# A change to a kernel

A Trainium2 kernel in raw Bass. Each change is traced through the code before it is run; then its result is given, and at the end why.

## The inputs

From the reference program:

~~~python
D_MODEL = 1024
BATCH = 1
SEQ = 1024
DEPTH = 1
DEC_BATCH = 8
DEC_SEQ = 1
PAST_LEN = 2048
PAGE_SIZE = 128
NSA_HEADS = 8
NSA_KV_HEADS = 2
NSA_GROUP = NSA_HEADS // NSA_KV_HEADS
HEAD_DIM = 64
ROPE_DIM = HEAD_DIM // 4
ROPE_THETA = 500000.0
CMP_BLOCK = 32
CMP_STRIDE = 16
SEL_BLOCK = 64
SEL_TOPN = 16
WINDOW = 512
Q_BLOCK = 128
FORCE_BONUS = 1000.0
N_NSA_ROWS = 4
DN_HEADS = 4
DN_HEAD_DIM = 128
DN_WIDTH = DN_HEADS * DN_HEAD_DIM
DN_CONV = 4
DN_CHUNK = 64
N_GROUPS = 4
EXPERTS_PER_GROUP = 8
N_EXPERTS = N_GROUPS * EXPERTS_PER_GROUP
TOP_K = 2
D_EXPERT = 512
MOE_BLOCK = 128
EPS = 1e-6
NSA_Q_COLS = NSA_HEADS * HEAD_DIM
NSA_KV_COLS = NSA_KV_HEADS * HEAD_DIM
SPLIT_SIZES = (NSA_Q_COLS,) + (NSA_KV_COLS,) * 6 + (NSA_HEADS * 3, 3 * DN_WIDTH, DN_HEADS, DN_HEADS, DN_WIDTH, D_MODEL, D_MODEL)
IN_COLS = sum(SPLIT_SIZES)
kernel_name = 'hybrid_nsa_gdn_hmoe_step'
~~~

The reference program's inputs, by name, type and shape:

~~~text
x_prompt: float32 [1, 1024, 1024]
x_sample: float32 [8, 1, 1024]
cache_nsa: float32 [1, 160, 128, 4, 2, 64]
page_table: int32 [8, 16]
state_win: float32 [1, 8, 512, 2, 2, 64]
state_dn_conv: float32 [1, 8, 3, 1536]
state_dn_S: float32 [1, 8, 4, 128, 128]
norm_mix: float32 [1, 1024]
w_in: float32 [1, 1024, 5408]
q_norm: float32 [1, 64]
k_norm: float32 [1, 3, 64]
cmp_pos: float32 [1, 2, 32, 64]
w_cmp: float32 [1, 2, 32, 64, 64]
dn_conv_w: float32 [1, 4, 1536]
dn_A_log: float32 [1, 4]
dn_dt_bias: float32 [1, 4]
dn_norm: float32 [1, 128]
w_proj_a: float32 [1, 512, 1024]
w_proj_b: float32 [1, 512, 1024]
w_out: float32 [1, 1024, 1024]
norm_ffn: float32 [1, 1024]
w_router_g: float32 [1, 1024, 4]
b_router_g: float32 [1, 4]
w_router_e: float32 [1, 1024, 32]
b_router_e: float32 [1, 32]
w_gate: float32 [1, 32, 1024, 512]
w_up: float32 [1, 32, 1024, 512]
w_down: float32 [1, 32, 512, 1024]
~~~

## The kernel

This version passes the check below. Parts that the changes do not touch are left out, as marked.

~~~python
from contextlib import ExitStack
import numpy as np
import concourse.bass as bass
from concourse import mybir
F32 = mybir.dt.float32
I32 = mybir.dt.int32
ALU = mybir.AluOpType
ACT = mybir.ActivationFunctionType
AX = mybir.AxisListType
P = 128
D = 1024
KD = D // P
TP = 1024
TS = 8
TT = TP + TS
NT = TP // P
PAST = 2048
# ... lines 18 to 20 left out
NH, NKV, HD = 8, 2, 64
ROT = 8
DH, DD = 4, 128
DW = DH * DD
NE, NG, EPG = 32, 4, 8
# ... lines 26 to 35 left out
QKV0, AB0, Z0, MA0, MB0 = 1304, 2840, 2848, 3360, 4384
RAB, RZ, RW = 1304, 1312, 1824
def constants():
    cols, where, at = [], {}, 0
# ... lines 40 to 89 left out
    def at(self, name, offset, shape, dt=F32):
        self.n += 1
        return self.nc.alloc_sbuf_tensor_at(f"{name}_{self.n}", shape, dt, offset=offset)
# ... lines 93 to 96 left out
        def sem(name):
            self.made.append(self.nc.alloc_semaphore(prefix + name))
            return self.made[-1]
# ... lines 100 to 104 left out
class Region:
    def __init__(self, L, start, end):
        self.L, self.start, self.end = L, start, end
    def __call__(self, name, shape, dt=F32):
        size = int(np.prod(shape[1:])) * (2 if dt == mybir.dt.bfloat16 else 4)
        r = self.L.at(name, self.start, shape, dt)
        self.start += (size + 31) // 32 * 32
        assert self.start <= self.end, (name, self.start, self.end)
        return r
BASE = 16512
A_HT = BASE
A_CONST = A_HT + KD * TT * 4
A_OB = A_CONST + ((CONST.shape[1] * 4 + 31) // 32) * 32
A_R = A_OB + DH * TT * 4
A_RS = A_R + NT * RW * 4
A_DN = A_RS + RW * 4
A_OA = A_DN + 12 * TT * 4
A_FREE = A_OA + DH * TT * 4
# ... lines 123 to 127 left out
A_W = A_R + (NT + 1) * D * 4
A_SMALL = A_END - 4096
A_OS = A_SMALL - 2048
def block_norm(nc, L, PS, C, x_p, x_s, gain, hT):
    ctx = ExitStack()
    with ctx:
        sem = L.signals.named("")
        x_loaded = [sem(f"n_x_loaded{i}") for i in range(3)]
        gain_loaded, squares_done, rs_ready, xn_ready, tp_done, ht_done, dve_step = map(
            sem, ("n_gain_loaded", "n_squares_done", "n_rs_ready", "n_xn_ready", "n_tp_done", "n_ht_done", "n_dve_step"))
        x = L.at("x", A_R, [P, 3, D])
        junk = L.at("junk", A_R + 12288, [P, D])
        xn = L.at("xn", A_R + 16384, [P, 2, D])
        ss = L.at("ss", A_R + 24576, [P, 16])
        rs = L.at("rs", A_R + 24576 + 64, [P, 16])
        g = L.at("gain", A_R + 24576 + 128, [P, KD])
        rows = [P] * NT + [TS]
# ... lines 145 to 199 left out
        self.engine, self.semaphore, self.n = engine, semaphore, 0
# ... lines 201 to 204 left out
def block_project(nc, L, PS, C, w_in, hT, R, Rs, dnT, state_conv, conv_w, A_log, dt_bias, q_norm, k_norm, state_win, ab_p, ab_s,
                  out_conv_p, out_conv_s, kv_p, kv_s, win_p, win_s):
    NC = 12
    NR = 4 + 3 * TS
    ctx = ExitStack()
    with ctx:
        sem = L.signals.named("p_")
        w_loaded = [sem(f"w_loaded{i}") for i in range(2)]
        mm_done, act_copied = sem("mm"), sem("act_copied")
        rows_loaded, rows_tp, tail_tp, tail_copied, conv_done, silu_done, sq_done, sum_done, sum_copied, root_done, bcast_done, unit_done = map(
            sem, ("rows_loaded", "rows_tp", "tail_tp", "tail_copied", "conv", "silu", "sq", "sum", "sum_copied", "root", "bcast", "unit"))
        par_loaded, gain_loaded, act_step, dve_step, qsq_done, qss_done, mean_done, r_done, gain_ready, x_done, xg_done, rope_done, stored = map(
            sem, ("par_loaded", "gain_loaded", "act_step", "dve_step", "qsq", "qss", "mean", "r", "gain", "x", "xg", "rope", "stored"))
        w = [L.at("w0", A_OB, [P, KD, 512]), L.at("w1", A_OA, [P, KD, 512])]
        wv = w_in.rearrange("(k p) n -> p k n", p=P)
        F = Region(L, A_FREE, A_END - 512)
        acc = F("conv_acc", [P, 2, TT])
        rows = L.at("conv_rows", A_FREE, [NR, NC * P])
# ... lines 223 to 226 left out
        ss, mean, r = (F("q_" + n, [P, NT + 1, 12]) for n in ("ss", "mean", "r"))
        par, y, z = F("decay_par", [P, 8]), F("decay_y", [P, NT, 4]), F("decay_z", [P, NT, 4])
        taps = F("conv_taps", [P, NC, NR])
        sq = F("q_sq", [P, 2, 12, HD])
# ... lines 231 to 235 left out
        for c, (pieces, at) in enumerate(loads):
# ... lines 237 to 255 left out
        Z = 6
# ... lines 257 to 304 left out
                    ins = nc.tensor.transpose(PS[4][:, c * NR:(c + 1) * NR], rows[0:NR, c * P:(c + 1) * P], C["ident"][0:NR, 0:NR])
# ... lines 306 to 311 left out
                    ins = nc.tensor.transpose(PS[7][0:3 + TS, x * P:(x + 1) * P], dnT[:, 4 * j + x, TP - 3:TT], C["ident"])
# ... lines 313 to 329 left out
                        ins = nc.tensor.matmul(out[:, t * P:(t + 1) * P], rn[:, k:k + 1].to_broadcast([P, P]), C["ident"], start=True, stop=True)
                else:
                    ins = nc.tensor.matmul(out[:, 0:TS], rn[0:TS, 64 + c:65 + c].to_broadcast([TS, P]), C["ident"][0:TS, 0:TS], start=True, stop=True)
# ... lines 333 to 503 left out
def block_delta(nc, L, PS, C, dnT, ab, S_out):
    ctx = ExitStack()
    with ctx:
        sem = L.signals.named("g_")
# ... lines 508 to 510 left out
        first_tp, wT_done, wT_copied, vnew_done, vnew_copied, o_done, qs_scaled, s_done, s_ready = map(
# ... lines 512 to 517 left out
        B = [t("B0", H4), t("B1", H4)]
# ... lines 519 to 537 left out
        def _(pe):
# ... lines 539 to 545 left out
            def rows(c):
                if c >= 2:
                    pe.wait_ge(vnew_copied, c - 1)
                    pe.wait_ge(qs_scaled, c - 1)
                for h in heads:
                    nc.tensor.transpose(PS[0][:, hs[h]], dnT[:, 4 + h, tok(c)], C["ident"])
                for h in heads:
                    ins = nc.tensor.transpose(PS[1][:, hs[h]], dnT[:, 8 + h, tok(c)], C["ident"])
                ins.then_inc(rows_tp, 1)
# ... lines 555 to 567 left out
                    ins = nc.tensor.transpose(PS[3][:, hs[h]], Bf[:, h, :], C["ident"])
# ... lines 569 to 656 left out
                    ins = nc.gpsimd.tensor_tensor(TU[c % 2][:, half, 0], bc2(C["ident"]), Bf[:, 2 * half:2 * half + 2, :], ALU.subtract)
# ... lines 658 to 701 left out
                    ins = nc.vector.scalar_tensor_tensor(TU[i][:, half, 1], v4(PS[3])[:, 2 * half:2 * half + 2, :], -1.0, bc2(C["ident"]), ALU.mult, ALU.add)
# ... lines 703 to 737 left out
        def _(act):
            def exps(c, d):
# ... lines 740 to 745 left out
                Dm, bias, scale = ((D1, gcol[i], -1.0), (D2, ngcol[i], 1.0))[d]
# ... lines 747 to 782 left out
def block_delta_sample(nc, L, PS, C, state_S, dnT, ab_s, Os, S_out):
    ctx = ExitStack()
    with ctx:
        sem = L.signals.named("e_")
        S_loaded = sem("S_loaded")
        S_stored = [sem("S_stored0"), sem("S_stored1")]
        diag_done, row_done, row_ready, kS_done, v_ready, vdiag_done, vb_done, T1_done, S_ready, o_done, o_copied, otp_done, dve_step = map(
# ... lines 790 to 816 left out
                nc.gpsimd.tensor_tensor(rdiag[:, i], C["ident"][0:TS, 0:TS].unsqueeze(1).to_broadcast([TS, DH, TS]),
                                        ab_s[0:TS, 0, 4 * i:4 * i + 4].unsqueeze(2).to_broadcast([TS, DH, TS]), ALU.mult).then_inc(diag_done, 1)
# ... lines 819 to 822 left out
                nc.gpsimd.tensor_tensor(diag[:, b % 2], C["ident"].unsqueeze(1).to_broadcast([P, DH, P]),
                                        vn[:, :, b].unsqueeze(2).to_broadcast([P, DH, P]), ALU.mult).then_inc(vdiag_done, 1)
# ... lines 825 to 848 left out
                ins = nc.tensor.transpose(PS[4][0:TS, h * P:(h + 1) * P], oT[:, h, :], C["ident"])
# ... lines 850 to 879 left out
def block_gate_compress(nc, L, PS, C, dnT, Os, R, Rs, dn_norm, obT, gates_p, gates_s, qT, kT, cmp_pos, w_cmp, cpos, kv_cmp):
    ctx = ExitStack()
    with ctx:
        sem = L.signals.named("h_")
        gain_loaded, silu_done, zg_done, sq_done, ss_done, mean_done, r_done, y_done, y_tp_done, ob_copied, dve_step = map(
            sem, ("gain", "silu", "zg", "sq", "ss", "mean", "r", "y", "y_tp", "ob_copied", "dve_step"))
        qk_tp_done, q_copied, k_copied = map(sem, ("qk_tp", "q_copied", "k_copied"))
        pos_loaded, pos_tp, pos_copied, w_loaded, half_done, x_copied, kv_done, c_done, c_copied, twin_ready = map(
            sem, ("pos_loaded", "pos_tp", "pos_copied", "w_loaded", "half", "x_copied", "kv", "c", "c_copied", "twin"))
        Wg = L.at("h_wg", A_OA, [P, 2, 16, 2, 64])
        T = Region(L, A_FREE, A_OS)
        sq, y, gain = T("h_sq", [P, 2, DH, P]), T("h_y", [P, 2, DH, P]), T("h_gain", [P, P])
        ss, mean, r = (T("h_" + s, [P, NT + 1, DH]) for s in ("ss", "mean", "r"))
# ... lines 893 to 938 left out
            nc.vector.tensor_tensor(twin[:, :], C["ident"][:, 0:64], C["ident"][:, 64:P], ALU.add).then_inc(twin_ready, 1)
# ... lines 940 to 971 left out
        def _(pe):
# ... lines 973 to 976 left out
                    ins = nc.tensor.transpose(PS[2 * (c % 2)][:, j * P:j * P + n], x[:, j * P:(j + 1) * P], C["ident"][0:n, 0:n])
# ... lines 978 to 981 left out
                    ins = nc.tensor.transpose(PS[2 * (c % 2) + 1][:, j * P:j * P + n], x[:, at:at + P], C["ident"][0:n, 0:n])
                ins.then_inc(qk_tp_done, 1)
            pe.wait_ge(pos_loaded, 32)
            nc.tensor.transpose(PS[6][:, 0:32], pos[:, :], C["ident"][0:32, 0:32]).then_inc(pos_tp, 1)
            pe.wait_ge(w_loaded, 128)
            pe.wait_ge(k_copied, NT + 1)
            for i in range(2):
                for l in range(16):
                    for g in range(2):
                        rows = slice(64 * g, 64 * g + 64)
# ... lines 992 to 995 left out
            for i in range(2):
                for l in range(16):
                    for a in range(2):
                        rows = slice(64 * a, 64 * a + 64)
# ... lines 1000 to 1010 left out
                    ins = nc.tensor.transpose(PS[c % 2][:, h * P:h * P + n], y[0:n, c % 2, h, :], C["ident"][0:n, 0:n])
# ... lines 1012 to 1028 left out
def block_cmp_norm(nc, L, PS, C, k_gain, n, B, kc, kcT, base, end, bank=0):
    ctx = ExitStack()
    with ctx:
        sem = L.signals.named(f"r{B}_")
        loaded, mean_done, r_done, k_ready, tp_done, copied, dve_step = map(sem, ("loaded", "mean", "r", "k_ready", "tp", "copied", "dve_step"))
        T = Region(L, base, end)
        gain = T("r_gain", [P, HD])
        sq = T("r_sq", [P, 2 * B, HD])
        mean, r = T("r_mean", [P, 2 * B]), T("r_r", [P, 2 * B])
# ... lines 1038 to 1075 left out
                nc.tensor.transpose(PS[bank + s % 2][:, 0:n], kc[:, s, :], C["ident"][0:n, 0:n]).then_inc(tp_done, 1)
def block_attend_prompt(nc, L, PS, C, qT, kT, kcT, kv_cmp, R, gates, oaT):
# ... lines 1078 to 1080 left out
    with ctx:
        sem = L.signals.named("a_")
        s_done, max_done, exp_done, sc_ready, tp_done, act_pt, dve_pt, pv_done, fin_done, o_done, dve_step, pool_step = map(
            sem, ("s", "max", "exp", "sc", "tp", "act_pt", "dve_pt", "pv", "fin", "o", "dve_step", "pool_step"))
        T = Region(L, A_MID - 2 * TT * 4, A_OA)
# ... lines 1086 to 1111 left out
        def at(i, branch, k):
            return (CMP, SEL + k * P, WINB + (k - window(i)) * P)[branch]
# ... lines 1114 to 1137 left out
        def _(pe):
            def score(u, k):
# ... lines 1140 to 1142 left out
                for piece in seg[k]:
# ... lines 1144 to 1146 left out
                    for part in piece:
# ... lines 1148 to 1157 left out
                        for g in range(2):
                            rows = slice(64 * g, 64 * g + 64)
# ... lines 1160 to 1163 left out
                                ins = nc.tensor.matmul(s[:, g, c:c + cols], C["ident"], mask, start=False, stop=(m == len(masks) - 1))
                    ins.then_inc(s_done, 1)
                    n += 1
            def turn(f):
# ... lines 1168 to 1181 left out
                        ins = nc.tensor.transpose(bank[0:keys, x * P:(x + 1) * P], Pb[u % 2][:, g, at:at + keys], C["ident"])
                ins.then_inc(tp_done, 1)
# ... lines 1184 to 1211 left out
        def copy_quad(engine, f):
            u, k, n, quad = stream[f]
            engine.wait_ge(tp_done, f + 1)
# ... lines 1215 to 1230 left out
        def _(dve):
# ... lines 1232 to 1250 left out
            def scales(u):
                i, j = units[u]
                dve.wait_ge(exp_done, piece_base[u + 1])
                if u >= 2:
                    dve.wait_ge(tp_done, last_of_unit[u - 2] + 1)
# ... lines 1256 to 1264 left out
            def finish(u):
# ... lines 1266 to 1268 left out
                if u >= 2:
                    dve.wait_ge(o_done, u - 1)
# ... lines 1271 to 1286 left out
        def _(pool):
            for u, (i, j) in enumerate(units):
# ... lines 1289 to 1292 left out
                nc.gpsimd.tensor_tensor(o, o, t[:, 2 * P:3 * P], ALU.add).then_inc(o_done, 1)
        @block.scalar
        def _(act):
            def exps(u, k):
# ... lines 1297 to 1299 left out
                if u >= 2:
                    act.wait_ge(tp_done, last_of_unit[u - 2] + 1)
                    act.wait_ge(sc_ready, u - 1)
                seen = 0
                for piece in seg[k]:
# ... lines 1305 to 1308 left out
                    for part in piece:
                        branch, a, k0, tiles, col = part
                        c0, c, w, o = stat(branch, 0), stat(branch, a), width(part), at(i, branch, k0)
                        for g in range(2):
                            ins = nc.scalar.activation(Pb[u % 2][:, g, o:o + w], S[n % 2][:, g, col:col + w], ACT.Exp,
                                                       bias=nmax[:, u % 2, c0 + g:c0 + g + 1], accum_out=total[:, u % 2, c + g:c + g + 1])
# ... lines 1315 to 1325 left out
def block_window_keys(nc, L, PS, C, state_win, page_table, qT, kT, gates_s, qbd, snew, g64, pages, sw):
    ctx = ExitStack()
    with ctx:
        sem = L.signals.named("w_")
        zeroed, qbd_ready, loaded, other_loaded, tp_done, act_copied, dve_copied, s_done, new_done = map(
            sem, ("zeroed", "qbd", "loaded", "other_loaded", "tp", "act_copied", "dve_copied", "s", "new"))
# ... lines 1332 to 1335 left out
        def _(sp):
            for b in range(TS):
                sp.dma_start(kw[:, b], state_win[b, :, 0:P].rearrange("(t p) c -> p t c", p=P)).then_inc(loaded, 16)
            sp.dma_start(pages[:, :], page_table.rearrange("(a b) n -> a (b n)", a=1)).then_inc(other_loaded, 16)
            sp.dma_start(g64[:, :], gates_s[:, :].rearrange("b (h i) -> b h i", i=3)).then_inc(other_loaded, 16)
            sp.wait_ge(other_loaded, 32)
        @block.gpsimd
        def _(pool):
            nc.gpsimd.memset(qbd[:, :, :], 0.0).then_inc(zeroed, 1)
            pool.wait_ge(zeroed, 1)
# ... lines 1346 to 1350 left out
        def _(pe):
            pe.wait_ge(loaded, 16 * TS)
            for b in range(TS):
# ... lines 1354 to 1356 left out
                    ins = nc.tensor.transpose(PS[b % 4][:, t * P:(t + 1) * P], kw[:, b, t, :], C["ident"])
                ins.then_inc(tp_done, 1)
# ... lines 1359 to 1366 left out
        def _(act):
            for b in range(0, TS, 2):
                act.wait_ge(tp_done, b + 1)
                nc.scalar.copy(kwT[:, b, :], PS[b % 4]).then_inc(act_copied, 1)
        @block.vector
        def _(dve):
            for b in range(1, TS, 2):
                dve.wait_ge(tp_done, b + 1)
                nc.vector.tensor_copy(kwT[:, b, :], PS[b % 4]).then_inc(dve_copied, 1)
            dve.wait_ge(s_done, 1)
            nc.vector.tensor_copy(snew[:, :], PS[5][0:64, 0:2]).then_inc(new_done, 1)
# ... lines 1378 to 1380 left out
def block_cache_keys(nc, L, PS, C, cache, pages, w_cmp, cpos, qbd, kcs, vcs):
    HP = NPAGE // 2
    ctx = ExitStack()
    with ctx:
        sem = L.signals.named("k_")
        loaded = [sem(f"loaded{i}") for i in range(3)]
        twin_ready, w_loaded, tp_done, act_copied, dve_copied, half_done, x_act, x_dve, s_done, kv_done, c_copied = map(
            sem, ("twin", "w_loaded", "tp", "act_copied", "dve_copied", "half", "x_act", "x_dve", "s", "kv", "c_copied"))
        X_ = Region(L, A_R, A_RS)
        W = X_("k_w", [P, 2, 8, 2, 64])
# ... lines 1391 to 1393 left out
        Y = Region(L, A_DN + 36864, A_OA - 2080)
        X = Y("k_X", [P, 4, P])
# ... lines 1396 to 1399 left out
        def copies(engine, parity, done):
            def copy(b, n):
                half, q = n // 6, n % 6
                engine.wait_ge(tp_done, QS * b + n + 1)
                src = PS[4 + n % 2]
                put = nc.scalar.copy if parity == 0 else nc.vector.tensor_copy
                at = 1024 * half + 512 * (q % 2)
                if b >= 2:
                    engine.wait_ge(half_done if q < 4 else s_done, b - 1)
                if q < 4:
                    s = src.rearrange("p (h q t) -> p t q h", q=8, t=2)
                    for g in range(2):
                        for t in range(2):
                            ins = put(T2[b % 2][64 * t:64 * t + 64, q // 2, g, :, at // 16:at // 16 + 32], s[64 * g:64 * g + 64, t])
                else:
                    ins = put(T3[b % 2][:, at:at + 512], src)
                ins.then_inc(done, 1)
            def halves(b):
# ... lines 1418 to 1421 left out
                if parity == 0:
                    nc.scalar.copy(X[64:P, :, 0:NCS], v[64:P, :, 1:NCS + 1]).then_inc(x_act, 1)
                else:
                    nc.vector.tensor_copy(X[0:64, :, 0:NCS], v[0:64, :, 0:NCS]).then_inc(x_dve, 1)
            def sums(b):
                engine.wait_ge(kv_done, b + 1)
                nc.vector.tensor_tensor(kcs[0:NCS, b, :], PS[7][0:NCS, 0:P], cpos[0:NCS, 0, :], ALU.add).then_inc(c_copied, 1)
                nc.vector.tensor_tensor(vcs[0:NCS, b, :], PS[7][0:NCS, P:2 * P], cpos[0:NCS, 1, :], ALU.add).then_inc(c_copied, 1)
# ... lines 1430 to 1442 left out
        def _(sp):
            for s, (b, half) in enumerate(steps):
                if s >= 3:
                    sp.wait_ge(tp_done, 6 * (s - 2))
                for p in range(HP):
                    page = sp.value_load(pages[0:1, NPAGE * b + HP * half + p:NPAGE * b + HP * half + p + 1], min_val=0, max_val=cache.shape[0] - 1)
                    sp.dma_start(stage[s % 3][:, p], cache[bass.ds(page, 1), :, 0:3 * P].rearrange("a t (i c) -> (a t) i c", c=P)).then_inc(loaded[s % 3], 16)
        @block.tensor
        def _(pe):
            def turn(b, n):
# ... lines 1453 to 1460 left out
                    ins = nc.tensor.transpose(PS[4 + n % 2][:, k * P:(k + 1) * P], stage[s % 3][:, 4 * (q % 2) + k, q // 2, :], C["ident"])
                ins.then_inc(tp_done, 1)
            def compress(b, c):
                i, g = c // 2, c % 2
                if c == 0:
                    pe.wait_ge(act_copied, QS // 2 * (b + 1))
                    pe.wait_ge(dve_copied, QS // 2 * (b + 1))
                    if b == 0:
                        pe.wait_ge(w_loaded, 128)
# ... lines 1470 to 1477 left out
            def scores(b, c):
                ins = nc.tensor.matmul(PS[c][0:64, :], qbd[:, b, :], T3[b % 2][:, 512 * c:512 * c + 512], start=(b == 0), stop=(b == TS - 1))
# ... lines 1480 to 1496 left out
                        if n < 4:
                            compress(b - 1, n)
                        elif n < 8:
                            scores(b - 1, n - 4)
                        elif n == 8:
                            join(b - 1)
        @block.vector
# ... lines 1504 to 1510 stand in the diff
        v_loaded, pool_v_loaded, act_v_loaded, vw_loaded = map(sem, ("v_loaded", "pool_v_loaded", "act_v_loaded", "vw_loaded"))
        c_done, grouped, g_copied, imp_done, ct_done, ct_copied, pd_done, pd_copied, pt_done, act_pt, dve_pt, o_done = map(
            sem, ("c", "grouped", "g_copied", "imp", "ct", "ct_copied", "pd", "pd_copied", "pt", "act_pt", "dve_pt", "o"))
        max_done, exp_done, p_ready, pg_ready, dve_step, pd_ready, o_copied, otp_done = map(
            sem, ("max", "exp", "p_ready", "pg_ready", "dve_step", "pd_ready", "o_copied", "otp"))
        X = Region(L, A_R, A_RS)
        v_lo = X("b_vlo", [P, 4, NPAGE, P])
        ss = X("b_ss", [64, PAST + 1])
# ... lines 1519 to 1523 left out
        v_hi = L.at("b_vhi", A_DN, [P, 4, NPAGE, P])
        vw_lo = L.at("b_vwlo", A_DN + 32768, [P, TS - 1, WIN // P, P])
# ... lines 1526 to 1529 left out
        def load_values(queue, first, end, loaded):
            for n in range(first, end):
                b, p = n // NPAGE, n % NPAGE
                v = v_lo[:, b] if b < 4 else v_hi[:, b - 4]
                page = queue.value_load(pages[0:1, n:n + 1], min_val=0, max_val=cache.shape[0] - 1)
                queue.dma_start(v[:, p, :], cache[bass.ds(page, 1), :, 3 * P:4 * P].rearrange("a t c -> (a t) c")).then_inc(loaded, 16)
        SP_END, POOL_END, ACT_MID, ACT_END = 46, 93, 101, TS * NPAGE
        @block.sync
        def _(sp):
            load_values(sp, 0, SP_END, v_loaded)
# ... lines 1540 to 1545 stand in the diff
        @block.tensor
        def _(pe):
            for b in range(TS):
                ins = nc.tensor.matmul(PS[6][0:64, 0:NCS], qbd[:, b, :], kcsT[:, b, 0:NCS], start=(b == 0), stop=(b == TS - 1))
            ins.then_inc(c_done, 1)
            pe.wait_ge(p_ready, 1)
            nc.tensor.matmul(PS[5][0:NCS, 0:64], pc[:, 0:NCS], C["group"][0:64, :], start=True, stop=True).then_inc(grouped, 1)
            pe.wait_ge(pg_ready, 1)
            nc.tensor.transpose(PS[7][0:NCS, 0:64], pcg[:, 0:NCS], C["ident"][0:64, 0:64]).then_inc(ct_done, 1)
# ... lines 1555 to 1557 left out
            for h in range(2):
                for t in range(8):
                    k = 8 * h + t
                    ins = nc.tensor.transpose(PS[4 + h][:, t * 64:(t + 1) * 64], ss[:, k * P:(k + 1) * P], C["ident"][0:64, 0:64])
                ins.then_inc(pt_done, 1)
            for t in range(NW):
                ins = nc.tensor.transpose(PS[0][:, t * 64:(t + 1) * 64], sw[:, t * P:(t + 1) * P], C["ident"][0:64, 0:64])
# ... lines 1565 to 1574 left out
            for half in range(2):
# ... lines 1576 to 1591 left out
                ins.then_inc(o_done, 1)
            pe.wait_ge(o_copied, 2)
            for b in range(TS):
                ins = nc.tensor.transpose(PS[3][:, 8 * b:8 * b + 8], osb[:, b, :], C["ident"][0:NH, 0:NH])
            ins.then_inc(otp_done, 1)
        @block.scalar
        def _(act):
            act.wait_ge(max_done, 1)
            nc.scalar.activation(pc[:, 0:NCS], PS[6][0:64, 0:NCS], ACT.Exp, bias=st[:, 0:1], accum_out=st[:, 1:2]).then_inc(exp_done, 1)
            act.wait_ge(grouped, 1)
            nc.scalar.copy(pgT[0:NCS, :], PS[5][0:NCS, 0:64]).then_inc(g_copied, 1)
            act.wait_ge(ct_done, 1)
            nc.scalar.copy(pcT[0:NCS, :], PS[7][0:NCS, 0:64]).then_inc(ct_copied, 1)
            act.wait_ge(max_done, 2)
            nc.scalar.activation(sw[:, 1:WIN + 1], sw[:, 1:WIN + 1], ACT.Exp, bias=st[:, 4:5], accum_out=st[:, 6:7]).then_inc(exp_done, 1)
            load_values(act, POOL_END, ACT_MID, act_v_loaded)
            act.wait_ge(max_done, 3)
            nc.scalar.activation(ss[:, :], ss[:, :], ACT.Exp, bias=st[:, 3:4], accum_out=st[:, 5:6]).then_inc(exp_done, 1)
            act.wait_ge(pt_done, 1)
            nc.scalar.copy(PT[:, 0:8, :], PS[4][:, :].rearrange("p (t r) -> p t r", r=64)).then_inc(act_pt, 1)
            load_values(act, ACT_MID, ACT_END, act_v_loaded)
        @block.vector
        def _(dve):
# ... lines 1615 to 1617 left out
            nc.vector.tensor_reduce(st[:, 4:5], sw[:, 1:WIN + 1], AX.X, ALU.max, negate=True).then_inc(max_done, 1)
# ... lines 1619 to 1622 left out
            nc.vector.tensor_scalar(pcg[:, 0:NCS], pc[:, 0:NCS], g64[:, 0:1], None, ALU.mult).then_inc(pg_ready, 1)
# ... lines 1624 to 1630 left out
            nc.vector.tensor_tensor(ss[:, 0:PAST].rearrange("r (s k) -> r s k", k=64), PS[8][0:64, 0:PAST].rearrange("r (s k) -> r s k", k=64),
                                    msk[:, 0:NSEL - 1].unsqueeze(2).to_broadcast([64, NSEL - 1, 64]), ALU.add)
            step(nc.vector.tensor_tensor(ss[:, PAST:PAST + 1], snew[:, 0:1], msk[:, NSEL - 1:NSEL], ALU.add))
            nc.vector.tensor_reduce(st[:, 3:4], ss[:, :], AX.X, ALU.max, negate=True).then_inc(max_done, 1)
            dve.wait_ge(exp_done, 3)
            step(nc.vector.reciprocal(st[:, 8:10], st[:, 5:7]))
            step(nc.vector.tensor_tensor(st[:, 10:12], st[:, 8:10], g64[:, 1:3], ALU.mult))
            nc.vector.memset(sw[:, 0:1], 0.0)
            step(nc.vector.tensor_scalar(ss[:, :], ss[:, :], st[:, 10:11], None, ALU.mult))
            step(nc.vector.tensor_scalar(sw[:, 1:WIN + 1], sw[:, 1:WIN + 1], st[:, 11:12], None, ALU.mult))
            nc.vector.tensor_scalar(pdd[:, 0, :], C["ident"][0:64, 0:64], ss[:, PAST:PAST + 1], None, ALU.mult).then_inc(pd_ready, 1)
            nc.vector.tensor_scalar(pdd[:, 1, :], C["ident"][0:64, 0:64], sw[:, WIN:WIN + 1], None, ALU.mult).then_inc(pd_ready, 1)
# ... lines 1643 to 1647 left out
            nc.vector.tensor_copy(pd[:, :, :], PS[6][0:TS, 0:P].rearrange("b (i r) -> b i r", r=64)).then_inc(pd_copied, 1)
            for i in range(2):
                dve.wait_ge(o_done, i + 1)
                for q in range(4):
                    ins = nc.vector.tensor_copy(osb[:, 4 * i + q, :], PS[1 + i][32 * q:32 * q + NH, 0:P])
                ins.then_inc(o_copied, 1)
            dve.wait_ge(otp_done, 1)
# ... lines 1655 to 1685 stand in the diff
                q, c = m // 2, 128 * (m % 2)
                if m % 2 == 0 and t0 == 0:
                    pe.wait_ge(g_loaded[q % 3], 32 * (q // 3 + 1))
                b = 4 * (u % 2)
                if u >= 2:
                    pe.wait_ge(t_done, 2 * (u - 1))
                for i in range(2):
                    for k in range(KD):
                        ins = nc.tensor.matmul(PS[b + i][:, 0:n], wg[q % 3][:, k, i, c:c + P], hT[:, k, t0:t0 + n], start=(k == 0), stop=(k == KD - 1))
                if u == 0:
                    pe.wait_ge(wab_loaded, 48)
                for i, (w, o) in enumerate(((wa, oaT), (wb, obT))):
                    for k in range(4):
                        ins = nc.tensor.matmul(PS[b + 2 + i][:, 0:n], w[:, k, m * P:(m + 1) * P], o[:, k, t0:t0 + n], start=(k == 0), stop=(k == 3))
                ins.then_inc(mm_done, 1)
        @block.scalar
        def _(act):
            for u, (m, t0, n) in enumerate(units):
                act.wait_ge(mm_done, u + 1)
# ... lines 1705 to 1709 left out
        def _(dve):
            for u, (m, t0, n) in enumerate(units):
                for i in range(2):
                    dve.wait_ge(sig_done, 2 * u + i + 1)
                    nc.vector.tensor_tensor(sg[u % 2][:, i, 0:n], sg[u % 2][:, i, 0:n], PS[4 * (u % 2) + 2 + i][:, 0:n], ALU.mult).then_inc(t_done, 1)
        @block.gpsimd
        def _(pool):
# ... lines 1717 to 1742 stand in the diff
            n = tiles[t][1]
            sp.wait_ge(h2_done, t + 1)
            sp.dma_start(h2_rows[t * P:t * P + n, :], h2[0:n, t % 2, :]).then_inc(h2_stored[t % 2], 16)
        @block.sync
        def _(sp):
            for t, n in tiles:
                if t >= 2:
                    sp.wait_ge(x1_done, t - 1)
# ... lines 1751 to 1758 stand in the diff
                    sp.dma_start(bias[:, NG:NG + NE], b_re.unsqueeze(0).to_broadcast([P, NE])).then_inc(small_loaded, 16)
                if t >= 1:
                    store(sp, t - 1)
            store(sp, NT)
            sp.wait_ge(h2_stored[0], 16 * 5)
            sp.wait_ge(h2_stored[1], 16 * 4)
            sp.wait_ge(zeroed, 1)
            sp.dma_start(h2_rows[TT:TT + 1, :], zrow[:, :]).then_inc(zero_stored, 16)
            sp.wait_ge(zero_stored, 16)
        @block.tensor
        def _(pe):
            def project(t, n):
                if t >= 2:
# ... lines 1772 to 1797 stand in the diff
            nc.vector.memset(zrow[:, :], 0.0).then_inc(zeroed, 1)
            nc.vector.memset(logits[:, NT, :], 0.0).then_inc(zeroed, 1)
# ... lines 1800 to 1819 stand in the diff
        @block.scalar
        def _(act):
            for t, n in tiles:
# ... lines 1823 to 1840 stand in the diff
                pool.wait_ge(mean_done, t + 1)
                nc.gpsimd.tensor_tensor(r[0:n, t:t + 1], mean[0:n, t:t + 1], C["mhalf"][0:n, 0:1], ALU.pow).then_inc(r_done, 1)
                pool.wait_ge(xn_done, t + 1)
                nc.gpsimd.tensor_tensor(h2[0:n, t % 2, :], h2[0:n, t % 2, :], gain[0:n, :], ALU.mult).then_inc(h2_done, 1)
def expert_weights(L, w_gate, w_up, w_down):
    sem = L.signals.named("f_")
    gu_loaded, d_loaded = ([sem(n + str(i)) for i in range(2)] for n in ("gu_loaded", "d_loaded"))
    W = [L.at(f"f_W{i}", A_W + 49152 * i, [P, 3 * 4096]) for i in range(2)]
    wg, wu = ([w[:, o:o + 4096].rearrange("p (k n) -> p k n", k=KD) for w in W] for o in (0, 4096))
    wd = [w[:, 8192:12288].rearrange("p (k n) -> p k n", k=4) for w in W]
    source = lambda w, e: w.rearrange("e (k p) n -> e p k n", p=P)[bass.ds(e, 1)].rearrange("a p k n -> (a p) k n")
    def load_gate_and_up(queue, par, e):
        for dst, w in ((wg[par], w_gate), (wu[par], w_up)):
            queue.dma_start(dst, source(w, e)).then_inc(gu_loaded[par], 16)
    def load_down(queue, par, e):
        queue.dma_start(wd[par], source(w_down, e)).then_inc(d_loaded[par], 16)
    return wg, wu, wd, gu_loaded, d_loaded, load_gate_and_up, load_down
def block_route(nc, L, PS, C, logits, weight, tokens, slot_weight, blocks, weights):
# ... lines 1859 to 1861 left out
    with ctx:
        sem = L.signals.named("t_")
        step_sem, exp_in, exp_done, a_ready, rank_done, iota_done, iota_ready, hot_ready, table_done = map(
            sem, ("step", "exp_in", "exp", "a_ready", "rank", "iota", "iota_ready", "hot_ready", "table"))
        load_gate_and_up, load_down = weights[5:]
        Y = Region(L, A_HT, A_CONST)
# ... lines 1868 to 1875 left out
        before = Y("t_before", [P, NT1 + 1, NE])
# ... lines 1877 to 1883 left out
        Z = Region(L, A_W + 49152, A_OA)
# ... lines 1885 to 1889 left out
        def _(dve):
# ... lines 1891 to 1905 left out
            V.tensor_tensor(ga[:, :, :], g, b3(mx[:, :, :], NG), ALU.subtract).then_inc(exp_in, 1)
# ... lines 1907 to 1978 left out
        def _(act):
            act.wait_ge(iota_done, 1)
            nc.scalar.copy(iota[:, :], PS[2][:, 0:P]).then_inc(iota_ready, 1)
# ... lines 1982 to 1999 left out
def block_experts(nc, L, PS, C, weights, h2_rows, tokens, slot_weight, blocks, y_p, y_s):
    ctx = ExitStack()
    with ctx:
        sem = L.signals.named("f_")
        counts_opened = sem("counts_opened")
        wg, wu, wd, gu_loaded, d_loaded, load_gate_and_up, load_down = weights
# ... lines 2006 to 2009 left out
        T = Region(L, A_HT, A_CONST)
# ... lines 2011 to 2065 left out
        def _(pool):
# ... lines 2067 to 2073 left out
            def gather_next(par, u, u_next, b):
                pool.wait_ge(tp_done[1 - par], u_next)
# ... lines 2076 to 2098 left out
        def _(pe):
            def transpose_rows(par, u):
                pe.wait_ge(x_loaded[par], 16 * u)
                for k in range(KD):
                    ins = nc.tensor.transpose(PS[k // 4][:, (k % 4) * P:(k % 4 + 1) * P], x[par][:, k * P:(k + 1) * P], C["ident"])
                ins.then_inc(tp_done[par], 1)
# ... lines 2105 to 2125 left out
                    ins = nc.tensor.transpose(PS[4][:, k * P:(k + 1) * P], a[:, k * P:(k + 1) * P], C["ident"])
# ... lines 2127 to 2130 left out
        def _(act):
            def copy_rows(par, u):
                act.wait_ge(tp_done[par], u + 1)
                nc.scalar.copy(xT[par][:, 0:4, :], PS[0][:, :].rearrange("p (k n) -> p k n", k=4)).then_inc(xT_act[par], 1)
# ... lines 2135 to 2146 left out
        def _(dve):
            def copy_rows(par, u):
                dve.wait_ge(tp_done[par], u + 1)
# ... lines 2150 to 2164 left out
def load_constants(nc, L, table):
    t = L.at("constants", A_CONST, [P, CONST.shape[1]])
    with nc.semaphore("constants_loaded") as loaded, nc.Block() as block:
# ... lines 2168 to 2172 left out
def build(nc, I, O):
    L = Layout(nc)
    whole = nc.alloc_psum_tensor("psum", [P, 4096], F32)
    PS = [whole[:, 512 * i:512 * i + 512] for i in range(8)] + [whole[:, :]]
    C = load_constants(nc, L, I["shape_constants"])
    hT = L.at("hT", A_HT, [P, KD, TT])
    R = L.at("R", A_R, [P, NT, RW])
    Rs = L.at("Rs", A_RS, [TS, RW])
    block_norm(nc, L, PS, C, I["x_prompt"], I["x_sample"], I["norm_mix"][0], hT)
    dnT = L.at("dnT", A_DN, [P, 12, TT])
    ab_p = L.at("ab_p", A_END - 512, [P, NT, 8])
    ab_s = L.at("ab_s", A_END - 256, [TS, 1, 8])
    rows = lambda ap: ap.rearrange("b t i g d -> b t (i g d)")
    block_project(nc, L, PS, C, I["w_in"][0], hT, R, Rs, dnT, I["state_dn_conv"][0], I["dn_conv_w"][0], I["dn_A_log"][0], I["dn_dt_bias"][0],
                  I["q_norm"][0], I["k_norm"][0], rows(I["state_win"][0]), ab_p, ab_s, O["conv_prompt"][0, 0], O["conv_sample"][0],
                  rows(O["kv_prompt"][0])[0], rows(O["kv_sample"][0])[:, 0], rows(O["win_prompt"][0])[0], rows(O["win_sample"][0]))
    obT = L.at("obT", A_OB, [P, DH, TT])
    Os = L.at("Os", A_OS, [TS, DW])
    block_delta(nc, L, PS, C, dnT, ab_p, O["S_prompt"][0, 0])
    block_delta_sample(nc, L, PS, C, I["state_dn_S"][0], dnT, ab_s, Os, O["S_sample"][0])
    L.signals.renew()
    S = Region(L, A_SMALL, A_END)
# ... lines 2195 to 2197 left out
    oaT = L.at("oaT", A_OA, [P, 4, TT])
    block_gate_compress(nc, L, PS, C, dnT, Os, R, Rs, I["dn_norm"][0], obT, gates_p, gates_s, qT, kT, I["cmp_pos"][0], I["w_cmp"][0], cpos, kv_cmp)
    block_cmp_norm(nc, L, PS, C, I["k_norm"][0, 2], NCP, 1, kv_cmp[0:NCP, 0:1, :], kcT, A_FREE, A_SMALL)
    block_attend_prompt(nc, L, PS, C, qT, kT, kcT, kv_cmp, R, gates_p, oaT)
    L.signals.renew()
    Z = Region(L, A_FREE, A_SMALL)
    kcs, vcs, kcsT, qbd = Z("kcs", [P, TS, P]), Z("vcs", [P, TS, P]), Z("kcsT", [P, TS, P]), Z("qbd", [P, TS, 64])
# ... lines 2205 to 2226 stand in the diff
_INS = ["x_prompt", "x_sample", "cache_nsa", "page_table", "state_win", "state_dn_conv", "state_dn_S",
        "norm_mix", "w_in", "q_norm", "k_norm", "cmp_pos", "w_cmp", "dn_conv_w", "dn_A_log", "dn_dt_bias", "dn_norm",
        "w_proj_a", "w_proj_b", "w_out", "norm_ffn", "w_router_g", "b_router_g", "w_router_e", "b_router_e",
        "w_gate", "w_up", "w_down"]
_OUTS = [("y_prompt", (1, TP, D)), ("y_sample", (TS, 1, D)), ("kv_prompt", (1, 1, TP, 4, NKV, HD)), ("kv_sample", (1, TS, 1, 4, NKV, HD)),
         ("win_prompt", (1, 1, WIN, 2, NKV, HD)), ("win_sample", (1, TS, WIN, 2, NKV, HD)),
         ("conv_prompt", (1, 1, 3, 3 * DW)), ("conv_sample", (1, TS, 3, 3 * DW)),
# ... lines 2234 to 2240 left out
    ins = {n: nc.dram_tensor(n, a.shape, mybir.dt.from_np(a.dtype), kind="ExternalInput").ap() for n, a in arrays.items()}
# ... lines 2242 to 2245 left out
~~~

## The check

Each version is built for the chip and then run in the instruction-level simulator with its race detector on. The run must end, and the outputs must be finite and agree with the reference within bounds. A version can fail by a data race, a semaphore race, a deadlock, NaN or inf, wrong values, a read of memory that it has not written, or a refusal by the build. The simulator fills memory that was never written with NaN and refuses most reads of bytes that still belong to an earlier tile. The race detector takes semaphore waits and drains, with what follows from them, as order. Queue order serves between TensorE's matmuls and transposes, except in the row-tile case below; on another engine it does not order a compute instruction's write after an earlier compute instruction's read, whatever the distance. It also counts as data races, when nothing orders them, two engines on one PSUM bank and 32-partition quadrant, reads included; two matmuls from different row tiles of one tiling mode into one bank and quadrant; and two Pool instructions in which different Q7 cores both read or both write the same 16 partitions, the cores being counted from each operand's start partition. A wait on an engine's compute instruction covers its earlier compute instructions. Most reads of SBUF or PSUM bytes last written under another tensor's name are refused, padding included.

## Change 1, to the kernel above

~~~diff
--- before.py
+++ after.py
@@ -1504,7 +1504,11 @@
         def _(dve):
             nc.vector.tensor_tensor(twin[:, :], C["ident"][:, 0:64], C["ident"][:, 64:P], ALU.add).then_inc(twin_ready, 1)
             copies(dve, 1, dve_copied)
-def block_attend_sample(nc, L, PS, C, cache, pages, state_win, kcsT, vcs, qbd, snew, g64, sw, Rs, oaT):
+def load_gate_weights(queue, w_in, q, wg, g_loaded):
+    wv = w_in.rearrange("(k p) n -> p k n", p=P)
+    for i, at in enumerate((MA0, MB0)):
+        queue.dma_start(wg[q % 3][:, :, i, :], wv[:, :, at + 256 * q:at + 256 * q + 256]).then_inc(g_loaded[q % 3], 16)
+def block_attend_sample(nc, L, PS, C, cache, pages, state_win, kcsT, vcs, qbd, snew, g64, sw, Rs, oaT, w_in, wg, g_loaded):
     ctx = ExitStack()
     with ctx:
         sem = L.signals.named("b_")
@@ -1540,6 +1544,8 @@
             for b in range(TS):
                 dst = vw_lo[:, b] if b < TS - 1 else vw_hi[:, 0]
                 sp.dma_start(dst, state_win[b, :, P:2 * P].rearrange("(t p) c -> p t c", p=P)).then_inc(vw_loaded, 16)
+            sp.wait_ge(o_done, 1)
+            load_gate_weights(sp, w_in, 0, wg, g_loaded)
         @block.gpsimd
         def _(pool):
             load_values(pool, SP_END, POOL_END, pool_v_loaded)
@@ -1655,31 +1661,29 @@
             o = PS[3][:, 0:64].rearrange("p (b h) -> p h b", h=NH)
             for g in range(2):
                 nc.vector.tensor_copy(oaT[64 * g:64 * g + 64, :, TP:TT], o[64 * g:64 * g + 64, 4 * g:4 * g + 4, :])
-def block_merge(nc, L, PS, C, w_in, w_a, w_b, hT, oaT, obT, mixed):
+def block_merge(nc, L, PS, C, w_in, w_a, w_b, w_out, hT, oaT, obT, mixed, wg, g_loaded, wo, wo_loaded):
     ctx = ExitStack()
     with ctx:
         sem = L.signals.named("x_")
         wab_loaded, mm_done, sig_done, t_done, m_done = map(sem, ("wab_loaded", "mm", "sig", "t", "m"))
-        g_loaded = [sem(f"g_loaded{i}") for i in range(3)]
-        wa = L.at("x_wa", A_R, [P, 4, D])
-        wb = L.at("x_wb", A_R + 16384, [P, 4, D])
+        wa = L.at("x_wa", A_DN, [P, 4, D])
+        wb = L.at("x_wb", A_DN + 16384, [P, 4, D])
         T = Region(L, A_R + 32768, A_R + 41856)
         sg = [T(f"x_sig{i}", [P, 2, 512]) for i in range(2)]
-        wg = [L.at(f"x_wg{i}", A_DN + 16384 * i, [P, KD, 2, 256]) for i in range(3)]
-        wv = w_in.rearrange("(k p) n -> p k n", p=P)
         units = [(m, t0, n) for m in range(KD) for t0, n in THIRDS]
         block = ctx.enter_context(nc.Block())
         @block.sync
         def _(sp):
             for g in range(2):
                 sp.dma_start(wa[64 * g:64 * g + 64, :, :], w_a[256 * g:256 * g + 256].rearrange("(j d) n -> d j n", d=HD)).then_inc(wab_loaded, 16)
-            for q in range(4):
-                if q == 1:
-                    sp.dma_start(wb[:, :, :], w_b.rearrange("(j p) n -> p j n", p=P)).then_inc(wab_loaded, 16)
+            sp.dma_start(wb[:, :, :], w_b.rearrange("(j p) n -> p j n", p=P)).then_inc(wab_loaded, 16)
+            for q in range(1, 4):
                 if q >= 3:
                     sp.wait_ge(mm_done, 6 * (q - 2))
-                for i, at in enumerate((MA0, MB0)):
-                    sp.dma_start(wg[q % 3][:, :, i, :], wv[:, :, at + 256 * q:at + 256 * q + 256]).then_inc(g_loaded[q % 3], 16)
+                load_gate_weights(sp, w_in, q, wg, g_loaded)
+            for i in range(2):
+                sp.wait_ge(mm_done, 6 * (i + 2))
+                sp.dma_start(wo[i][:, :, :], w_out[512 * i:512 * i + 512].rearrange("(k p) n -> p k n", p=P)).then_inc(wo_loaded, 16)
         @block.tensor
         def _(pe):
             for u, (m, t0, n) in enumerate(units):
@@ -1717,26 +1721,28 @@
             for u, (m, t0, n) in enumerate(units):
                 pool.wait_ge(t_done, 2 * u + 2)
                 nc.gpsimd.tensor_tensor(mixed[m][:, t0:t0 + n], sg[u % 2][:, 0, 0:n], sg[u % 2][:, 1, 0:n], ALU.add).then_inc(m_done, 1)
-def block_out(nc, L, PS, C, x_p, x_s, w_out, norm_ffn, w_rg, w_re, b_rg, b_re, mixed, x1, h2_rows, logits, y_p, y_s):
+def block_out(nc, L, PS, C, x_p, x_s, norm_ffn, w_rg, w_re, b_rg, b_re, mixed, wo, wo_loaded, h2_rows, logits, y_p, y_s):
     ctx = ExitStack()
     with ctx:
         sem = L.signals.named("o_")
-        w_loaded, small_loaded, zeroed, zero_stored, mm_done, x1_done, sq_done, mean_done, r_done, xn_done, h2_done, tp_done, h2T_done, lg_done, lg_copied, bias_done = map(
-            sem, ("w_loaded", "small", "zeroed", "zero_stored", "mm", "x1", "sq", "mean", "r", "xn", "h2", "tp", "h2T", "lg", "lg_copied", "bias"))
+        small_loaded, scaled, zeroed, zero_stored, mm_done, x1_done, sq_done, mean_done, r_done, xn_done, h2_done, tp_done, x1T_done, lg_done, lg_copied, summed = map(
+            sem, ("small", "scaled", "zeroed", "zero_stored", "mm", "x1", "sq", "mean", "r", "xn", "h2", "tp", "x1T", "lg", "lg_copied", "summed"))
         x_loaded = [sem("x_loaded0"), sem("x_loaded1")]
         h2_stored = [sem("h2_stored0"), sem("h2_stored1")]
-        x1_stored = sem("x1_stored")
-        wo = L.at("o_w", A_HT, [P, KD, D])
-        Y = Region(L, A_DN, A_OA)
+        x1_stored = [sem(f"x1_stored{i}") for i in range(3)]
+        Y = Region(L, A_HT, A_CONST)
         x = Y("o_x", [P, 2, D])
         junk = Y("o_junk", [P, D])
         h2 = Y("o_h2", [P, 2, D])
-        h2T = Y("o_h2T", [P, 2, KD, P])
+        x1T = Y("o_x1T", [P, 2, KD, P])
         gain = Y("o_gain", [P, D])
-        wr = Y("o_wr", [P, KD, NG + NE])
-        bias = Y("o_bias", [P, NG + NE])
-        zrow = Y("o_zero", [1, D])
-        ss, mean, r = Y("o_ss", [P, 16]), Y("o_mean", [P, 16]), Y("o_r", [P, 16])
+        Z = Region(L, A_DN, A_DN + 32768)
+        x1 = Z("o_x1", [P, 3, D])
+        wr = Z("o_wr", [P, KD, NG + NE])
+        gk = Z("o_gk", [P, KD])
+        bias = Z("o_bias", [P, NG + NE])
+        zrow = Z("o_zero", [1, D])
+        ss, mean, r = Z("o_ss", [P, 16]), Z("o_mean", [P, 16]), Z("o_r", [P, 16])
         tiles = [(t, P) for t in range(NT)] + [(NT, TS)]
         block = ctx.enter_context(nc.Block())
         def store(sp, t):
@@ -1751,8 +1757,8 @@
                 src = x_p[0, t * P:(t + 1) * P, :] if t < NT else x_s[:, 0, :]
                 sp.dma_start(x[0:n, t % 2, :], src).then_inc(x_loaded[t % 2], 16)
                 if t == 0:
-                    sp.dma_start(wo[:, :, :], w_out.rearrange("(k p) n -> p k n", p=P)).then_inc(w_loaded, 16)
                     sp.dma_start(gain[:, :], norm_ffn.unsqueeze(0).to_broadcast([P, D])).then_inc(small_loaded, 16)
+                    sp.dma_start(gk[:, :], norm_ffn.rearrange("(k p) -> p k", p=P), allow_slow_non_contiguous=True).then_inc(small_loaded, 16)
                     sp.dma_start(wr[:, :, 0:NG], w_rg.rearrange("(k p) n -> p k n", p=P)).then_inc(small_loaded, 16)
                     sp.dma_start(wr[:, :, NG:NG + NE], w_re.rearrange("(k p) n -> p k n", p=P)).then_inc(small_loaded, 16)
                     sp.dma_start(bias[:, 0:NG], b_rg.unsqueeze(0).to_broadcast([P, NG])).then_inc(small_loaded, 16)
@@ -1772,26 +1778,26 @@
                     pe.wait_ge(x1_done, t - 1)
                 for half in range(2):
                     for k in range(KD):
-                        ins = nc.tensor.matmul(PS[2 * (t % 2) + half][0:n, :], mixed[k][:, t * P:t * P + n], wo[:, k, 512 * half:512 * half + 512], start=(k == 0), stop=(k == KD - 1))
+                        ins = nc.tensor.matmul(PS[2 * (t % 2) + half][0:n, :], mixed[k][:, t * P:t * P + n], wo[k // 4][:, k % 4, 512 * half:512 * half + 512], start=(k == 0), stop=(k == KD - 1))
                 ins.then_inc(mm_done, 1)
-            pe.wait_ge(w_loaded, 16)
+            pe.wait_ge(wo_loaded, 32)
             project(0, P)
             for t, n in tiles:
                 if t + 1 < len(tiles):
                     project(*tiles[t + 1])
-                pe.wait_ge(h2_done, t + 1)
+                pe.wait_ge(x1_done, t + 1)
                 if t >= 1:
-                    pe.wait_ge(h2T_done, t)
+                    pe.wait_ge(x1T_done, t)
                 for k in range(KD):
-                    ins = nc.tensor.transpose(PS[4 + k // 4][:, (k % 4) * P:(k % 4) * P + n], h2[0:n, t % 2, k * P:(k + 1) * P], C["ident"][0:n, 0:n])
+                    ins = nc.tensor.transpose(PS[4 + k // 4][:, (k % 4) * P:(k % 4) * P + n], x1[0:n, t % 3, k * P:(k + 1) * P], C["ident"][0:n, 0:n])
                 ins.then_inc(tp_done, 1)
-                pe.wait_ge(h2T_done, t + 1)
+                pe.wait_ge(x1T_done, t + 1)
                 if t == 0:
-                    pe.wait_ge(small_loaded, 80)
+                    pe.wait_ge(scaled, 1)
                 if t >= 2:
                     pe.wait_ge(lg_copied, t - 1)
                 for k in range(KD):
-                    ins = nc.tensor.matmul(PS[6 + t % 2][0:n, 0:NG + NE], h2T[:, t % 2, k, 0:n], wr[:, k, :], start=(k == 0), stop=(k == KD - 1))
+                    ins = nc.tensor.matmul(PS[6 + t % 2][0:n, 0:NG + NE], x1T[:, t % 2, k, 0:n], wr[:, k, :], start=(k == 0), stop=(k == KD - 1))
                 ins.then_inc(lg_done, 1)
         @block.vector
         def _(dve):
@@ -1800,20 +1806,24 @@
             dve.wait_ge(zeroed, 2)
             def copy_logits(t, n):
                 dve.wait_ge(lg_done, t + 1)
-                nc.vector.tensor_tensor(logits[0:n, t, :], PS[6 + t % 2][0:n, 0:NG + NE], bias[0:n, :], ALU.add).then_inc(lg_copied, 1)
-            dve.wait_ge(small_loaded, 80)
+                nc.vector.scalar_tensor_tensor(logits[0:n, t, :], PS[6 + t % 2][0:n, 0:NG + NE], r[0:n, t:t + 1], bias[0:n, :], ALU.mult, ALU.add).then_inc(lg_copied, 1)
+            dve.wait_ge(small_loaded, 96)
+            nc.vector.tensor_tensor(wr[:, :, :], wr[:, :, :], gk[:, :].unsqueeze(2).to_broadcast([P, KD, NG + NE]), ALU.mult).then_inc(scaled, 1)
             for t, n in tiles:
                 dve.wait_ge(mm_done, t + 1)
                 dve.wait_ge(x_loaded[t % 2], 16 * (t // 2 + 1))
+                if t >= 3:
+                    dve.wait_ge(sq_done, t - 2)
+                    dve.wait_ge(tp_done, t - 2)
+                    dve.wait_ge(x1_stored[t % 3], 16 * (t // 3))
                 for half in range(2):
                     s = slice(512 * half, 512 * half + 512)
-                    ins = nc.vector.tensor_tensor(x1[0:n, t, s], PS[2 * (t % 2) + half][0:n, :], x[0:n, t % 2, s], ALU.add)
+                    ins = nc.vector.tensor_tensor(x1[0:n, t % 3, s], PS[2 * (t % 2) + half][0:n, :], x[0:n, t % 2, s], ALU.add)
                 ins.then_inc(x1_done, 1)
                 dve.wait_ge(r_done, t + 1)
                 if t >= 2:
                     dve.wait_ge(h2_stored[t % 2], 16 * (t // 2))
-                    dve.wait_ge(tp_done, t - 1)
-                nc.vector.tensor_scalar(h2[0:n, t % 2, :], x1[0:n, t, :], r[0:n, t:t + 1], None, ALU.mult).then_inc(xn_done, 1)
+                nc.vector.tensor_scalar(h2[0:n, t % 2, :], x1[0:n, t % 3, :], r[0:n, t:t + 1], None, ALU.mult).then_inc(xn_done, 1)
                 if t >= 1:
                     copy_logits(*tiles[t - 1])
             copy_logits(*tiles[NT])
@@ -1823,18 +1833,19 @@
                 act.wait_ge(x1_done, t + 1)
                 if t >= 1:
                     act.wait_ge(sq_done, t)
-                nc.scalar.activation(junk[0:n, :], x1[0:n, t, :], ACT.Square, accum_out=ss[0:n, t:t + 1]).then_inc(sq_done, 1)
-                act.dma_start(y_p[t * P:(t + 1) * P, :] if t < NT else y_s, x1[0:n, t, :]).then_inc(x1_stored, 16)
+                nc.scalar.activation(junk[0:n, :], x1[0:n, t % 3, :], ACT.Square, accum_out=ss[0:n, t:t + 1]).then_inc(sq_done, 1)
+                act.dma_start(y_p[t * P:(t + 1) * P, :] if t < NT else y_s, x1[0:n, t % 3, :]).then_inc(x1_stored[t % 3], 16)
                 act.wait_ge(tp_done, t + 1)
                 if t >= 2:
                     act.wait_ge(lg_done, t - 1)
                 for half in range(2):
-                    ins = nc.scalar.copy(h2T[:, t % 2, 4 * half:4 * half + 4, 0:n], PS[4 + half][:, :].rearrange("p (k n) -> p k n", k=4)[:, :, 0:n])
-                ins.then_inc(h2T_done, 1)
-            act.wait_ge(x1_stored, 16 * (NT + 1))
+                    ins = nc.scalar.copy(x1T[:, t % 2, 4 * half:4 * half + 4, 0:n], PS[4 + half][:, :].rearrange("p (k n) -> p k n", k=4)[:, :, 0:n])
+                ins.then_inc(x1T_done, 1)
+            for s in x1_stored:
+                act.wait_ge(s, 16 * 3)
         @block.gpsimd
         def _(pool):
-            pool.wait_ge(small_loaded, 80)
+            pool.wait_ge(small_loaded, 96)
             for t, n in tiles:
                 pool.wait_ge(sq_done, t + 1)
                 nc.gpsimd.tensor_scalar(mean[0:n, t:t + 1], ss[0:n, t:t + 1], 1.0 / D, EPS, ALU.mult, ALU.add).then_inc(mean_done, 1)
@@ -2205,22 +2216,25 @@
     snew, g64 = Z("snew", [64, 2]), Z("g64", [64, 3])
     pages = Z("pages", [1, TS * NPAGE], I32)
     sw = L.at("sw", A_OA - 2080, [64, WIN + 1])
+    wg = [L.at(f"x_wg{i}", at, [P, KD, 2, 256]) for i, at in enumerate((A_R, A_R + 16384, A_DN + 32768))]
+    wo = [L.at(f"o_w{i}", at, [P, 4, D]) for i, at in enumerate((A_R + 16384, A_DN + 32768))]
+    g_loaded = [nc.alloc_semaphore(f"g_loaded{i}") for i in range(3)]
+    wo_loaded = nc.alloc_semaphore("wo_loaded")
     block_window_keys(nc, L, PS, C, rows(I["state_win"][0]), I["page_table"], qT, kT, gates_s, qbd, snew, g64, pages, sw)
     cache = I["cache_nsa"][0].rearrange("n t i g d -> n t (i g d)")
     block_cache_keys(nc, L, PS, C, cache, pages, I["w_cmp"][0], cpos, qbd, kcs, vcs)
     block_cmp_norm(nc, L, PS, C, I["k_norm"][0, 2], NCS, TS, kcs[0:NCS, :, :], kcsT, A_R, A_RS, 4)
-    block_attend_sample(nc, L, PS, C, cache, pages, rows(I["state_win"][0]), kcsT, vcs, qbd, snew, g64, sw, Rs, oaT)
+    block_attend_sample(nc, L, PS, C, cache, pages, rows(I["state_win"][0]), kcsT, vcs, qbd, snew, g64, sw, Rs, oaT, I["w_in"][0], wg, g_loaded)
     L.signals.renew()
     lo, hi = L.at("mixed_lo", A_R + 41856, [P, 4, TT]), L.at("mixed_hi", A_FREE, [P, 4, TT])
     mixed = [(lo, hi)[m // 4][:, m % 4, :] for m in range(KD)]
-    block_merge(nc, L, PS, C, I["w_in"][0], I["w_proj_a"][0], I["w_proj_b"][0], hT, oaT, obT, mixed)
+    block_merge(nc, L, PS, C, I["w_in"][0], I["w_proj_a"][0], I["w_proj_b"][0], I["w_out"][0], hT, oaT, obT, mixed, wg, g_loaded, wo, wo_loaded)
     K = Region(L, A_OB, A_R)
     logits, tokens, weight, blocks = K("logits", [P, NT + 1, NG + NE]), K("tokens", [P, MAXBLK + 2, 2], I32), K("weight", [P, NT + 1, 2]), K("blocks", [1, 64], I32)
     slot_weight = K("slot_weight", [P, MAXBLK])
-    x1 = L.at("x1", A_R, [P, NT + 1, D])
     h2_rows = nc.dram_tensor("h2_rows", [TT + 1, D], F32, kind="Internal").ap()
-    block_out(nc, L, PS, C, I["x_prompt"], I["x_sample"], I["w_out"][0], I["norm_ffn"][0], I["w_router_g"][0], I["w_router_e"][0],
-              I["b_router_g"][0], I["b_router_e"][0], mixed, x1, h2_rows, logits, O["y_prompt"][0], O["y_sample"][:, 0])
+    block_out(nc, L, PS, C, I["x_prompt"], I["x_sample"], I["norm_ffn"][0], I["w_router_g"][0], I["w_router_e"][0],
+              I["b_router_g"][0], I["b_router_e"][0], mixed, wo, wo_loaded, h2_rows, logits, O["y_prompt"][0], O["y_sample"][:, 0])
     weights = expert_weights(L, I["w_gate"][0], I["w_up"][0], I["w_down"][0])
     block_route(nc, L, PS, C, logits, weight, tokens, slot_weight, blocks, weights)
     block_experts(nc, L, PS, C, weights, h2_rows, tokens, slot_weight, blocks, O["y_prompt"][0], O["y_sample"][:, 0])
~~~

### Trace

1. Hunks in order.
 - New `load_gate_weights`: two DMAs into `wg[q % 3]`, +32 on `g_loaded[q % 3]`.
 - `block_attend_sample`: SP waits `o_done` 1, then loads group 0 into `wg[0]`.
 - `block_merge`: `wa`/`wb` move to A_DN; groups 1 to 3 are loaded here; `wo[0]`, `wo[1]` are loaded after `mm_done` 12 and 18.
 - `block_out` names: Y moves to A_HT, Z to A_DN; `x1` becomes three slots; `gk`, `scaled`, `x1T`, three `x1_stored`.
 - `block_out` SP: `gk` DMA added, `wo` DMA removed.
 - `block_out` PE: split `wo`, transposes read `x1`, wait on `scaled`.
 - DVE: `wr` scaled, logits multiplied by `r`, slot waits added, one `tp_done` wait dropped. ACT and Pool: slots and count 96.
 - `build`: `wg`, `wo` and four semaphores allocated outside `L.signals`.

2. Space. `wg[i]` is 8*2*256*4 = 16384 bytes, and `wo[i]` is 4*1024*4 = 16384. `wg[0]` holds A_R+0..16384, `wg[1]` and `wo[0]` A_R+16384..32768, `sg` 32768..40960, `mixed_lo` 41856..58368. A_RS is A_R + 8*1824*4 = 58368, so the last fits. `wg[2]` and `wo[1]` hold A_DN+32768..49152, and dnT's area is 12*1032*4 = 49536.
 Y: 8192+4096+8192+8192+4096 = 32768, against 8*1032*4 = 33024. It fits with 256 bytes over. Z: 12288+1152+32+160+4096+192 = 17920, below 32768, hence disjoint from `wo[1]`.

3. Does the early load into `wg[0]` hit live bytes? `v_lo = X("b_vlo", [P, 4, NPAGE, P])` starts at A_R; NPAGE is 2048/128 = 16, so one batch takes 8192 bytes and `wg[0]` covers batches 0 and 1. Their pages n = 0..31 are all SP loads (SP_END is 46). The PE loop `for half in range(2)` ends each turn with `ins.then_inc(o_done, 1)`, and DVE drains `osb[:, 4 * i + q, :]` from `PS[1 + i]` after `o_done` i+1, so half 0 is batches 0..3, all of `v_lo`. Its matmul lines are left out; the printed layout and the copies place the reads of `v_lo` before `o_done` 1, and a wait on a PE instruction covers the earlier ones. `ss` begins at A_R+32768 and stays clear. SP has issued all its earlier loads before this wait, so nothing PE needs sits behind it.

4. Does the load survive the block change and `L.signals.renew()`? `g_loaded` comes from `nc.alloc_semaphore`, so it is not in `self.made`; the body of renew is left out. In merge, PE waits `g_loaded[q % 3]` for 32*(q//3+1): q=0 needs 32 on semaphore 0, supplied earlier; q=1 and 2 need 32; q=3 needs 64 on semaphore 0. The second pair is issued after `mm_done` 6, which follows PE's wait at 32, so the two fills cannot be mixed. The writer's name is `x_wg0`, the reader's too.

5. Reuse in merge. Each q spans two m and three thirds, six units. q=3 waits `mm_done` 6 and overwrites `wg[0]`, read by units 0..5. `wo[0]` waits 12: units 6..11 have finished with `wg[1]`. `wo[1]` waits 18: units 12..17 have finished with `wg[2]`. Each `wg` fill was waited on by PE before those counts. `wab_loaded` gets three DMAs, 48, matching the PE wait. `wa`, `wb` cover A_DN..+32768, whose last user `v_hi` ended with its block. SP's waits need nothing later from SP except q=3, issued already.

6. `wo` in `block_out`: 32 on `wo_loaded` is two full DMAs. `wo[k // 4][:, k % 4, ...]` equals row block k of `w_out[512 * i...]`. Y overwrites hT only after merge's block, where its last reads are.

7. `small_loaded` now counts gain, gk, two of wr, two of bias: 6*16 = 96, met by DVE and Pool. PE's old wait is replaced by `scaled`, raised by the DVE multiply that itself follows 96. Could PE read an unscaled `wr`? Its first logits matmul waits `scaled` 1. `gk[p,k]` is norm_ffn[128k+p], the row order of `wr[p,k]`. The DMA moves single elements, about 1024 in all with a flag that asks for it; far below 65,535 per engine, a limit the Trainium skill gives.

8. Values: r * (x1 @ (gain*w)) + bias equals the former logits up to rounding. `scalar_tensor_tensor` has one PSUM tensor, one SBUF tensor and a [P,1] scalar, all starting at partition 0. The Trainium skill allows at most one PSUM tensor input on VectorE. `copy_logits(t-1)` runs after `r_done` t+1, so `r` is there; the last call follows `r_done` 9.

9. Slots of `x1`. At t=3 DVE overwrites slot 0: `sq_done` 1 (ACT read), `tp_done` 1 (PE read), `x1_stored[0]` 16 (store). At t=5: slot 2, 3, 3, 16. At t=8: slot 2, `sq_done` 6, `tp_done` 6, `x1_stored[2]` 32, tiles 2 and 5. All right.
 What of DVE's own read, the `tensor_scalar` into h2? Queue order does not count there. At turn t-1 DVE waits `h2_stored[(t-1)%2]` for 16*((t-1)//2); for t=3 that is tile 0's store, which follows `h2_done` 1, which follows Pool's `xn_done` 1. The same chain holds at t=8: turn 7 waits `h2_stored[1]` 48, tiles 1, 3, 5. Ordered.

10. The dropped `tp_done` wait before h2: PE no longer reads h2, and the remaining readers are Pool and the store, covered by `h2_stored`. x1T slot t%2: ACT waits `lg_done` t-1. Banks 4 and 5: PE waits `x1T_done` t. Banks 6 and 7: `lg_copied` t-1. Banks 0 to 3: `x1_done` t-1.

11. Deadlock? PE turn t projects t+1 (needs `x1_done` t), then waits `x1_done` t+1. DVE turn t needs project(t), done in PE turn t-1, and `tp_done` t-2; DVE turn t-1 needs `lg_done` t-1, PE turn t-2. All look back. ACT's end: nine stores over three slots, three each, 48 apiece.

12. Nothing fails in the printed lines. The riskiest new access is the `wg[0]` load over `v_lo`, closed by `sp.wait_ge(o_done, 1)`; next is the DVE write-after-read on `x1`, closed through `h2_stored`. What remains uncertain is the unprinted renew and half-loop. The forecast is a pass.

Verdict before the run: it passes the check (chance of passing: 87 in 100).

### Result

The version passed the check.

## Why change 1 passed

A near version failed with a semaphore race:

~~~text
SemaphoreRace: PE (I-16322) waits for semaphore $104 wo_loaded >= 16, which can be met by SP (I-15385) (incremented it to 16) and also by SP (I-15387) (incremented it to 32): on hardware the wait may pass after either.
~~~

From that version to this one:

~~~diff
--- before.py
+++ after.py
@@ -1779,8 +1779,7 @@
                 for half in range(2):
                     for k in range(KD):
-                        if t == 0 and half == 0 and k % 4 == 0:
-                            pe.wait_ge(wo_loaded, 16 * (k // 4 + 1))
                         ins = nc.tensor.matmul(PS[2 * (t % 2) + half][0:n, :], mixed[k][:, t * P:t * P + n], wo[k // 4][:, k % 4, 512 * half:512 * half + 512], start=(k == 0), stop=(k == KD - 1))
                 ins.then_inc(mm_done, 1)
+            pe.wait_ge(wo_loaded, 32)
             project(0, P)
             for t, n in tiles:
~~~

The riskiest point is that two `w_out` loads share one semaphore. In `block_merge`, SP issues the `wo[0]` load after `mm_done` 12 and the `wo[1]` load after `mm_done` 18. Both carry `.then_inc(wo_loaded, 16)`, and SP never waits for the first to finish before it issues the second, so the two can be in flight together.

The near version waited `wo_loaded` for 16 before the first use of `wo[0]` and for 32 before `wo[1]`. Its message says the wait for 16 "can be met by SP (I-15385) (incremented it to 16) and also by SP (I-15387) (incremented it to 32)". The two instructions are likely those two loads, and the wait the one for `k // 4 == 0`.

This version has one `pe.wait_ge(wo_loaded, 32)` before `project(0, P)`. Two loads of 16 make 32, so only both together meet it, whichever lands first.

The deciding rule, that an increment which a wait did not count but which could meet it in place of a counted one must be ordered after the wait or after the increments that it counted, comes from the message and the check. The Trainium skill's DMA page gives the chip's reason: two DMAs in flight on one semaphore can fill each other's count, and completion is not FIFO per issuing engine. A stale `wo[0]` in the near version on a chip is not run.

The trace in hindsight. The forecast was right. Step 6 holds the deciding fact, "two full DMAs" for the count 32, but it does not ask which load could meet a smaller count. Step 12 ranks `wg[0]` over `v_lo` and the `x1` slots as riskiest and does not name `wo_loaded`.

Step 5 is false in "except q=3, issued already": `mm_done` 12 and 18 cover units 0 to 17, which use q = 0 to 2, so neither wait needs q=3.

Step 3 rested on left-out matmul lines of the half loop, and step 4 on the left-out body of renew. The pass settles both doubts for the simulator's check only.

To carry over. When a load is split into two DMAs that share one semaphore and nothing orders the first's completion before the second's issue, check that the consumer waits for the full sum and not for the first DMA's share.
